# Weight-tile streaming: paired DMA loads into a six-slot raw ring from T_PAIRS on, with the gate bias row sharing the last slot

A Trainium2 kernel in raw Bass, reviewed for correctness before it was run.

## The reference

~~~python
import jax, jax.numpy as jnp
from jax import lax
import numpy as np
D_MODEL = 1024
BATCH = 1
SEQ = 512
DEPTH = 1
CHUNK = 64
MIX_WIDTH = D_MODEL
POOL_WIDTH = MIX_WIDTH // 2
POOL_WINDOWS = (2, 4, 8, 16)
POOL_GROUPS = len(POOL_WINDOWS)
POOL_GROUP_DIM = POOL_WIDTH // POOL_GROUPS
ATTN_WIDTH = MIX_WIDTH - POOL_WIDTH
HEAD_DIM = 64
N_Q_HEADS = ATTN_WIDTH // HEAD_DIM
N_KV_HEADS = 2
GQA_GROUP = N_Q_HEADS // N_KV_HEADS
KV_WIDTH = N_KV_HEADS * HEAD_DIM
WINDOW = 128
WINDOW_CHUNKS = max(1, int(round(WINDOW / CHUNK)))
IN_WIDTH = POOL_WIDTH + ATTN_WIDTH + 2 * KV_WIDTH
PEER_HEADS = 8
PEER_NKEYS = 128
PEER_EXPERTS = PEER_NKEYS * PEER_NKEYS
PEER_TOPK = 16
PEER_QDIM = 256
PEER_HALF = PEER_QDIM // 2
PEER_TOKEN_BLOCK = 128
PLE_DIM = 256
LN_EPS = 1e-5
DEEPNORM_ALPHA = (2.0 * DEPTH) ** 0.25
DEEPNORM_BETA = (8.0 * DEPTH) ** -0.25
kernel_name = "hybrid_pool_swa_peer_deepnorm"
def _layer_norm(x, g, b):
    xf = x.astype(jnp.float32)
    mu = jnp.mean(xf, axis=-1, keepdims=True)
    var = jnp.mean(jnp.square(xf - mu), axis=-1, keepdims=True)
    y = (xf - mu) * lax.rsqrt(var + LN_EPS)
    return (y * g.astype(jnp.float32) + b.astype(jnp.float32)).astype(x.dtype)
def _alibi_slopes(n):
    return np.array([2.0 ** (-8.0 * (h + 1) / n) for h in range(n)], dtype=np.float32)
def _pool_mixer(u, w_groups, scale):
    B, S, _ = u.shape
    ug = u.reshape(B, S, POOL_GROUPS, POOL_GROUP_DIM).astype(jnp.float32)
    cs = jnp.cumsum(ug, axis=1)
    pos1 = jnp.arange(1, S + 1).astype(jnp.float32)[None, :, None]
    outs = []
    for gi, w in enumerate(POOL_WINDOWS):
        c = cs[:, :, gi]
        lag = jnp.pad(c, ((0, 0), (w, 0), (0, 0)))[:, :S]
        cnt = jnp.minimum(pos1, float(w))
        outs.append((c - lag) / cnt - ug[:, :, gi])
    d = jnp.stack(outs, axis=2).astype(u.dtype)
    y = jnp.einsum('bsgc,gcd->bsgd', d, w_groups)
    return y.reshape(B, S, POOL_WIDTH) * scale
def _window_attention(q, k, v, sinks):
    B, S, _ = q.shape
    nc = S // CHUNK
    W = WINDOW_CHUNKS
    L = W * CHUNK
    qc = q.reshape(B, nc, CHUNK, N_KV_HEADS, GQA_GROUP, HEAD_DIM)
    def band(t):
        tc = t.reshape(B, nc, CHUNK, N_KV_HEADS, HEAD_DIM)
        tp = jnp.pad(tc, ((0, 0), (W - 1, 0), (0, 0), (0, 0), (0, 0)))
        return jnp.concatenate([tp[:, j:j + nc] for j in range(W)], axis=2)
    kb, vb = band(k), band(v)
    s = jnp.einsum('bcqkgd,bcskd->bckgqs', qc, kb).astype(jnp.float32) * (HEAD_DIM ** -0.5)
    q_pos = np.arange(CHUNK)[:, None]
    k_off = np.arange(L)[None, :] - (W - 1) * CHUNK
    dist = np.abs(q_pos - k_off).astype(np.float32)
    slopes = _alibi_slopes(N_Q_HEADS).reshape(N_KV_HEADS, GQA_GROUP)
    bias = jnp.asarray(-slopes[:, :, None, None] * dist[None, None])
    valid = (np.arange(nc)[:, None] - (W - 1) + np.arange(L)[None, :] // CHUNK) >= 0
    s = s + bias[None, None]
    s = jnp.where(jnp.asarray(valid)[None, :, None, None, None, :], s, -1e30)
    sink = sinks.astype(jnp.float32).reshape(N_KV_HEADS, GQA_GROUP)[None, None, :, :, None, None]
    m = jnp.maximum(jnp.max(s, axis=-1, keepdims=True), sink)
    e = jnp.exp(s - m)
    pr = e / (jnp.sum(e, axis=-1, keepdims=True) + jnp.exp(sink - m))
    o = jnp.einsum('bckgqs,bcskd->bcqkgd', pr.astype(v.dtype), vb)
    return o.reshape(B, S, ATTN_WIDTH)
def _peer(h, wq, subkeys, u_tab, v_tab):
    B, S, D = h.shape
    T = B * S
    K = PEER_TOPK
    xt = h.reshape(T, D)
    q = (xt @ wq).reshape(T, PEER_HEADS, 2, PEER_HALF).astype(jnp.float32)
    s = jnp.einsum('thpd,hpnd->thpn', q, subkeys.astype(jnp.float32))
    sv, si = lax.top_k(s, K)
    comb = (sv[:, :, 0, :, None] + sv[:, :, 1, None, :]).reshape(T, PEER_HEADS, K * K)
    cs, ci = lax.top_k(comb, K)
    ia = jnp.take_along_axis(si[:, :, 0], ci // K, axis=-1)
    ib = jnp.take_along_axis(si[:, :, 1], ci % K, axis=-1)
    idx = ia * PEER_NKEYS + ib
    g = jax.nn.softmax(cs, axis=-1).astype(h.dtype)
    nb = T // PEER_TOKEN_BLOCK
    def block(args):
        xb, eb, gb = args
        a = jnp.einsum('td,thkd->thk', xb, u_tab[eb])
        w = gb * jax.nn.gelu(a, approximate=False)
        return jnp.einsum('thk,thkd->td', w, v_tab[eb])
    out = lax.map(block, (xt.reshape(nb, PEER_TOKEN_BLOCK, D),
                          idx.reshape(nb, PEER_TOKEN_BLOCK, PEER_HEADS, K),
                          g.reshape(nb, PEER_TOKEN_BLOCK, PEER_HEADS, K)))
    return out.reshape(B, S, D)
def setup_inputs(seed: int = 0) -> dict:
    key = jax.random.key(seed)
    ks = jax.random.split(key, 24)
    f32 = jnp.float32
    D = D_MODEL
    nrm = lambda k, shape, sc: jax.random.normal(k, shape, f32) * sc
    return {
        "x": nrm(ks[0], (BATCH, SEQ, D), 1.0),
        "p": nrm(ks[1], (DEPTH, BATCH, SEQ, PLE_DIM), 1.0),
        "ln_in_g": 1.0 + nrm(ks[2], (D,), 0.02),
        "ln_in_b": nrm(ks[3], (D,), 0.02),
        "w_in": nrm(ks[4], (DEPTH, D, IN_WIDTH), D ** -0.5),
        "pool_w": nrm(ks[5], (DEPTH, POOL_GROUPS, POOL_GROUP_DIM, POOL_GROUP_DIM), POOL_GROUP_DIM ** -0.5),
        "pool_scale": 1.0 + nrm(ks[6], (DEPTH, POOL_WIDTH), 0.02),
        "attn_sinks": nrm(ks[7], (DEPTH, N_Q_HEADS), 0.5),
        "w_o": nrm(ks[8], (DEPTH, MIX_WIDTH, D), MIX_WIDTH ** -0.5 * DEEPNORM_BETA),
        "ln1_g": 1.0 + nrm(ks[9], (DEPTH, D), 0.02),
        "ln1_b": nrm(ks[10], (DEPTH, D), 0.02),
        "peer_wq": nrm(ks[11], (DEPTH, D, PEER_HEADS * PEER_QDIM), D ** -0.5),
        "peer_subkeys": nrm(ks[12], (DEPTH, PEER_HEADS, 2, PEER_NKEYS, PEER_HALF), PEER_HALF ** -0.5),
        "peer_u": nrm(ks[13], (DEPTH, PEER_EXPERTS, D), D ** -0.5),
        "peer_v": nrm(ks[14], (DEPTH, PEER_EXPERTS, D), DEEPNORM_BETA),
        "ple_w": nrm(ks[15], (DEPTH, PLE_DIM, D), PLE_DIM ** -0.5 * DEEPNORM_BETA),
        "ple_gate_w": nrm(ks[16], (DEPTH, D, D), D ** -0.5),
        "ple_gate_b": nrm(ks[17], (DEPTH, D), 0.01),
        "ln2_g": 1.0 + nrm(ks[18], (DEPTH, D), 0.02),
        "ln2_b": nrm(ks[19], (DEPTH, D), 0.02),
    }
def reference(x, p, ln_in_g, ln_in_b, w_in, pool_w, pool_scale, attn_sinks, w_o,
              ln1_g, ln1_b, peer_wq, peer_subkeys, peer_u, peer_v,
              ple_w, ple_gate_w, ple_gate_b, ln2_g, ln2_b):
    h = _layer_norm(x, ln_in_g, ln_in_b)
    s_q = POOL_WIDTH
    s_k = s_q + ATTN_WIDTH
    s_v = s_k + KV_WIDTH
    for i in range(DEPTH):
        z = h @ w_in[i]
        y_pool = _pool_mixer(z[..., :s_q], pool_w[i], pool_scale[i])
        y_attn = _window_attention(z[..., s_q:s_k], z[..., s_k:s_v], z[..., s_v:], attn_sinks[i])
        mix = jnp.concatenate([y_pool, y_attn], axis=-1) @ w_o[i]
        h = _layer_norm(DEEPNORM_ALPHA * h + mix, ln1_g[i], ln1_b[i])
        ffn = _peer(h, peer_wq[i], peer_subkeys[i], peer_u[i], peer_v[i])
        gate = jax.nn.sigmoid(h @ ple_gate_w[i] + ple_gate_b[i])
        ple = gate * (p[i] @ ple_w[i])
        h = _layer_norm(DEEPNORM_ALPHA * h + ffn + ple, ln2_g[i], ln2_b[i])
    return h
_drawn_inputs = setup_inputs
def setup_inputs(seed=0):
    import zlib
    import numpy as np
    out = dict(_drawn_inputs(seed))
    spreads = {}
    factors = {'pool_scale': 2.742,
     'attn_sinks': 18.644,
     'ple_gate_b': 57.938,
     'ln2_g': 8.472,
     'ln2_b': 8.285}
    for name, (base, spread) in spreads.items():
        noise = np.random.default_rng([zlib.crc32(name.encode()), seed]).standard_normal(out[name].shape)
        drawn = base * np.exp(spread * noise) if base else spread * noise
        out[name] = __import__('jax').numpy.asarray(drawn.astype(out[name].dtype))
    for name, factor in factors.items():
        out[name] = (out[name] * factor).astype(out[name].dtype)
    return out
~~~

## The kernel before

This version passed the check below.

Parts that the change does not touch are left out, as marked.

~~~python
from contextlib import ExitStack
import numpy as np
import concourse.bass as bass
from concourse import mybir
F32 = mybir.dt.float32
F16 = mybir.dt.float16
U32 = mybir.dt.uint32
ALU = mybir.AluOpType
ACT = mybir.ActivationFunctionType
AX = mybir.AxisListType
P = 128
D = 1024
T = 512
TT = T // P
ND = TT - 1
TD = ND * P
KD = D // P
HALF = 512
CHUNK = 64
HD = 64
NCH = T // CHUNK
PAIRS = 4
GROUPS = 4
WINDOWS = (2, 4, 8, 16)
PAD = 16
HEADS = 8
K = 16
NKEY = 128
N_IN, N_O, N_Q, N_G, N_U = 10, 8, 16, 8, 128
COLUMNS = ("k", "v", "q0", "q1", "u0", "q2", "u1", "q3", "u2", "u3")
IN_SBUF = {name: i + 1 for i, name in enumerate(COLUMNS)}
T_IN = 0
T_O = T_IN + N_IN
T_Q = T_O + N_O
T_G = T_Q + N_Q
T_U = T_G + N_G
AREA = 21500
RING = 4
SPLIT_AHEAD = 2
SELECT_AHEAD = 3
LOAD_AHEAD = 6
S_ACT = 16.0
S_W = 256.0
S_V = 16.0
S_G = 64.0
ALPHA = 2.0 ** 0.25
EPS = 1e-5
NEG = -1e30
LOWEST = -3.0e38
U_TOPK = 32
U_SOFTMAX = 8
U_GATES = TD // 8
U_KEPT = 8
POOL_FIRST, POOL_TILES = T_Q + SPLIT_AHEAD, N_Q + N_G + U_TOPK
SELECTION = ((0, 1, 0, TT), (1, 2, 2, 2), (3, 2, 2, 2), (5, 2, 2, 2), (7, 1, 2, 2),
             (1, 2, 0, 2), (3, 2, 0, 2), (5, 2, 0, 2), (7, 1, 0, 2))
LATTER_HALF = 5
LOWS_IN_WINDOW = (4, 2, 3, 1, 3, 1, 3, 2, 2, 0, 3, 2, 5, 4, 5, 4, 3, 3, 6)
DOTS_IN_UNIT = ((0, 0),) * 5 + ((0, 4), (4, 4), (4, 4), (4, 8))
assert len(LOWS_IN_WINDOW) == 2 * len(SELECTION) + 1 and len(DOTS_IN_UNIT) == len(SELECTION) and sum(LOWS_IN_WINDOW) == POOL_TILES
U_EARLY = U_TOPK + U_SOFTMAX + U_GATES + U_KEPT
N_BOTH = N_U - U_EARLY
T_BOTH = T_U + U_EARLY
T_LATE = T_BOTH + 2 * N_BOTH
N_LATE = U_EARLY
T_ALL = T_LATE + N_LATE
T_END = T_ALL - RING
STORED = (N_LATE - U_KEPT) // 4
EIGHTS = N_BOTH // 8
TOK = 32
GCH = TD // TOK
WIDE, NARROW = 4, 4
N_CAND = WIDE * K + (K - WIDE) * NARROW
HK = HEADS * K
ROW_RING = 8
TU = TD - TOK
EXTRA = TOK * HK // P
EXTRA_TILE, EXTRA_AT = TU // P, TU % P
FREE_SLOTS = 4
EARLY_SLOTS = 8
EARLY = sum(map(sum, DOTS_IN_UNIT))
KEPT_DOTS = 12
EIGHT_DOTS = (23, 23, 22)
EIGHT_SUMS = (24,)
LATE_SUMS = (10, 10, 10, 10, 10, 9, 9, 9, 9, 9, 9)
# ... lines 86 to 88 left out
BATCH = 16
VG = 4
GG = 8
FINAL_ORDER = (ND, *range(ND))
LAST_PIECES = ((2 * ND - 2, 0, HALF), (2 * ND - 1, HALF, HALF // 2), (2 * ND, HALF + HALF // 2, HALF // 2))
GAINS_BY_DVE, GAINS_BY_ACT = (0, 2, 4, 6, 7), (1, 3, 5)
LOWS_BY_DVE, LOWS_BY_POOL = (0, 1, 3, 5, 7), (2, 4, 6)
GATE_ORDER = (ND, *range(ND))
POOL_ADDS = ((), (0, 1, 2))
# ... lines 98 to 115 left out
    if n - EARLY >= ROW_RING:
        return n - ROW_RING
    return n - EARLY_SLOTS if n - EARLY < FREE_SLOTS else -1
class Tile:
    def __init__(self, c, k=0, it=0):
        self.c, self.k, self.it = c, k, it
        self.n = c + k * it if k else c
        self.slot = c % RING
        self.round = c // RING + (k // RING) * it if k else c // RING
    def plus(self, d):
        return Tile(self.c + d, self.k, self.it)
    @property
    def scale(self):
        is_v = self.c >= T_LATE - 2 or T_BOTH + 3 <= self.c and (self.c - T_BOTH) % 2 == 1
        return S_V if is_v else S_W
class Tally:
    def __init__(self, eng, sem):
        self.eng, self.sem, self.count, self.turns = eng, sem, 0, 0
    def mark(self, instruction):
# ... lines 135 to 145 left out
def layer(nc, tiles, u_rows, v_rows, x, ple_in, ple_w, norms, gate_b, small, pool_w, subkeys, alibi, ident, iota_oh, iota_k,
          out):
    gelu_dram = nc.dram_tensor("gelu_scratch", [STORED, P, VG, TD], F32, kind="Internal").ap()
    gates_dram = nc.dram_tensor("gates_scratch", [GCH, P, P, TOK], F32, kind="Internal").ap()
    with ExitStack() as ctx:
        def sb(name, shape, dt=F32):
            return ctx.enter_context(nc.sbuf_tensor(name, shape, dt))
        def sem(name):
            return ctx.enter_context(nc.semaphore(name))
        bank = ctx.enter_context(nc.psum_tensor("bank", [P, 8, HALF], F32))
        probe = bank[:, 4:6, :].rearrange("p a n -> p (a n)")
        raw = sb("raw", [P, RING, D])
        cut = sb("cut", [P, RING, 2, D], F16)
        hn = sb("hn", [P, TT, D])
        hT = sb("hT", [P, 2, KD, T], F16)
        norm_rows = sb("norm_rows", [P, 2, D])
        gate_b_row = sb("gate_b_row", [P, D])
        gain_scaled = sb("gain_scaled", [P, 2, KD])
        last_stats = sb("last_stats", [P, 6 * len(LAST_PIECES)])
        stats = sb("stats", [P, TT, 12])
        moments = sb("moments", [P, TT, 2])
        word = sb("word", [P, 1])
        window_word = sb("window_word", [P, 1])
        variance = sb("variance", [P, TT])
        std = sb("std", [P, TT])
        rstd = sb("rstd", [P, TT])
# ... lines 172 to 278 left out
        assert taken[0] <= AREA - 2 * D
        def halves_of(t):
            return cut_end[t.n - T_END] if isinstance(t.n, int) and t.n >= T_END else cut[:, t.slot]
        def free_slot(eng, t):
            if not (isinstance(t.n, int) and t.n >= T_END):
                at_least(eng, tile_used, t.n - RING + 1)
        def weight_halves(i, slot):
            end = N_BOTH + N_LATE - RING
            return weight_end[:, i - end] if isinstance(i, int) and i >= end else weight_cut[:, slot]
        ident_in, small_in, consts_in, tables_in, ple_loaded, subkeys_in, norms_in = (sem(n) for n in (
            "ident_in", "small_in", "consts_in", "tables_in", "ple_loaded", "subkeys_in", "norms_in"))
        x_in = [sem(f"x_in{t}") for t in range(TT)]
        tile_in = [sem(f"tile_in{s}") for s in range(RING)]
        hi_cut, lo_cut, tile_used = sem("hi_cut"), sem("lo_cut"), sem("tile_used")
        raw_scaled = sem("raw_scaled")
        columns_out = sem("columns_out")
        stats_done, rstd_done, norm_done = sem("stats_done"), sem("rstd_done"), sem("norm_done")
        shift_done, centred, rows_scaled = sem("shift_done"), sem("centred"), sem("rows_scaled")
        centred_first = sem("centred_first")
        turned, turned_hi, turned_lo = sem("turned"), sem("turned_hi"), sem("turned_lo")
        gained_by_dve, gained_by_act = sem("gained_by_dve"), sem("gained_by_act")
        first_lo_by_pool, gain_scaled_done = sem("first_lo_by_pool"), sem("gain_scaled_done")
        pads_zero, v_turned, v_band_done = sem("pads_zero"), sem("v_turned"), sem("v_band_done")
# ... lines 302 to 327 left out
            "experts_done", "final_sum", "final_done", "stored"))
        final_scaled, pool_final = sem("final_scaled"), sem("pool_final")
        dve_own = sem("dve_own")
        window_open = sem("window_open")
        extra_h_in, ones_done, probe_done = sem("extra_h_in"), sem("ones_done"), sem("probe_done")
        extra_turned, extra_gelu, extra_done = (sem(n) for n in ("extra_turned", "extra_gelu", "extra_done"))
        block = ctx.enter_context(nc.Block())
        @block.sync
        def _(sp):
            def load(t):
                at_least(sp, lo_cut, t.plus(1 - RING).n)
                src = tiles[t.n] if isinstance(t.n, int) else tiles[bass.ds(t.n, 1)].rearrange("a p n -> (a p) n")
                sp.dma_start(raw[:, t.slot, :], src).then_inc(tile_in[t.slot], 16)
            def store_gelu(group, slot, expert):
                sp.wait_ge(columns_out, N_IN + N_Q + 1 + expert)
                dst = gelu_dram[group, :, slot, :] if isinstance(group, int) else \
                    gelu_dram[bass.ds(group, 1), :, slot, :].rearrange("a p t -> (a p) t")
                sp.dma_start(dst, gelu_out[:, slot, :]).then_inc(gelu_stored[slot], 16)
            def load_gates(group, half):
                first = GG * group + U_EARLY if group < EIGHTS else GG * (group - EIGHTS)
                chunks = slice(GCH // 2 * half, GCH // 2 * (half + 1) - (1 if group == 0 and half else 0))
                at_least(sp, weight_done, GG * (group - 1))
# ... lines 350 to 356 left out
            def load_norms(stage):
                at_least(sp, norm_done, TT * stage)
                sp.dma_start(norm_rows[:], norms[stage].partition_broadcast(P)).then_inc(norms_in, 16)
            for t in range(TT):
                sp.dma_start(hn[:, t, :], x[t * P:(t + 1) * P, :]).then_inc(x_in[t], 16)
# ... lines 362 to 365 left out
            load(Tile(2))
            sp.dma_start(alibi_sb, alibi).then_inc(consts_in, 16)
            sp.dma_start(pool_w_sb, pool_w).then_inc(consts_in, 16)
            load(Tile(3))
            load_norms(0)
            sp.dma_start(ple_in_sb, ple_in).then_inc(ple_loaded, 16)
            sp.dma_start(ple_w_sb, ple_w).then_inc(ple_loaded, 16)
            sp.dma_start(iota_oh_sb[:], iota_oh).then_inc(tables_in, 16)
            sp.dma_start(iota_k_sb[:], iota_k).then_inc(tables_in, 16)
            sp.dma_start(gate_b_row[:], gate_b.partition_broadcast(P)).then_inc(tables_in, 16)
            for n in range(4, T_Q + RING):
                if n == T_O + 4:
                    load_norms(1)
                load(Tile(n))
            sp.wait_ge(resid_done, 8)
            sp.dma_start(subkeys_sb, subkeys).then_inc(subkeys_in, 16)
            sp.wait_ge(norm_done, 2 * TT - 1)
            for g in range(P // TOK):
                sp.dma_start(extra_h[g * TOK:(g + 1) * TOK, :],
# ... lines 385 to 398 left out
            def store_gates(chunk, s, target):
# ... lines 400 to 402 left out
                sp.dma_start(dst, gate_chunk[:, s]).then_inc(gates_stored[s], 16)
            def build_gates(it):
                for s in range(2):
                    for j in range(4):
                        c = e0 + 4 * s + j
                        load(Tile(T_U + c + LOAD_AHEAD, 8, it))
                        store_gelu(e0 // 4 + s + 2 * it, j, c + 8 * it)
                        if j == 1 and s == 1:
                            store_gates(2 * it, 0, 16 * it + 8)
                        if j == 1 and s == 0 and not (isinstance(it, int) and it == 0):
                            store_gates(2 * it - 1, 1, 16 * it)
            build_gates(0)
            with sp.Fori(1, U_GATES // 8) as it:
                build_gates(it)
            for c in range(U_EARLY - U_KEPT, U_EARLY):
                load(Tile(T_U + c + LOAD_AHEAD))
                if c == U_EARLY - U_KEPT + 1:
                    for s in range(2):
                        sp.wait_ge(gates_stored[s], 16 * (GCH // 2 - s))
                    load_gates(0, 0)
                    load_gates(0, 1)
                    store_gates(GCH - 1, 1, TD // 4)
# ... lines 425 to 472 left out
        def _(pool):
            own = Tally(pool, pool_own)
            def add_b(stage):
                for i in POOL_ADDS[stage]:
                    pool.wait_ge(centred, TT - 2 + i + 1)
                    at_least(pool, norm_done, TT * stage + i)
                    rows_t = hn[:, norm_order(stage)[i], :]
                    nc.gpsimd.tensor_tensor(rows_t, rows_t, norm_rows[:, 1, :], ALU.add).then_inc(norm_done, 1)
            for k in LOWS_BY_POOL:
                pool.wait_ge(turned_hi, k + 1)
                nc.gpsimd.tensor_tensor(hT[:, 1, k, :], x_turned[:, k, :], hT[:, 0, k, :],
                                        ALU.subtract).then_inc(first_lo_by_pool, 1)
            pool.wait_ge(norms_in, 16)
            pool.wait_ge(turned_lo, len(LOWS_BY_DVE))
            for t in range(TT):
                nc.gpsimd.tensor_tensor(hn[:, t, :], hn[:, t, :], norm_rows[:, 0, :], ALU.mult).then_inc(rows_scaled, 1)
                pool.wait_ge(rows_scaled, t + 1)
                nc.gpsimd.tensor_tensor(hn[:, t, :], hn[:, t, :], norm_rows[:, 1, :], ALU.add).then_inc(norm_done, 1)
            pool.wait_ge(pads_zero, 3)
            pool.wait_ge(consts_in, 16 * 2)
# ... lines 493 to 506 left out
                                                 ALU.mult))
                own.settle()
                nc.gpsimd.tensor_tensor(pool_d[:, g, :], pool_d[:, g, :], u[:, PAD:],
                                        ALU.subtract).then_inc(pool_d_done, 1)
            add_b(1)
            pool.wait_ge(lo_cut, POOL_FIRST)
            def pool_low(t):
                pool.wait_ge(hi_cut, t.n + 1)
                pool.wait_ge(tile_used, t.n - RING + 1)
                nc.gpsimd.tensor_tensor(cut[:, t.slot, 1, :], raw[:, t.slot, :], cut[:, t.slot, 0, :],
                                        ALU.subtract).then_inc(lo_cut, 1)
            def gather(n):
                table = u_rows if n < EXTRA + HK else v_rows
                ids = extra_id[:, n:n + 1] if n < EXTRA else expert_id[:, (n - EXTRA) % HK:(n - EXTRA) % HK + 1]
                at_least(pool, rows_used, row_before(n) + 1)
                nc.gpsimd.indirect_dma_start(
                    expert_rows[row_slot(n)], None, table,
                    bass.IndirectOffsetOnAxis(ap=ids, axis=0)
                ).then_inc(rows_in[row_slot(n)], 16)
# ... lines 526 to 550 left out
            for pair in range(U_GATES // 2):
                t = Tile(T_U + U_TOPK + U_SOFTMAX + 2 * pair + SPLIT_AHEAD)
                pool.wait_ge(onehot_done, pair + 1)
                pool.wait_ge(lo_cut, t.n)
                pool_low(t)
                for n in range(EARLY + ROW_RING + 2 * pair, EARLY + ROW_RING + 2 * pair + 2):
# ... lines 557 to 561 left out
            own.link(nc.gpsimd.tensor_tensor(hn[:, 0, :], hn[:, 0, :], norm_rows[:, 0, :], ALU.mult))
            nc.gpsimd.tensor_tensor(hn[:, 0, :], hn[:, 0, :], norm_rows[:, 1, :], ALU.add).then_inc(pool_final, 1)
            pool.wait_ge(centred, TT * 2 - 1)
            nc.gpsimd.tensor_tensor(hn[:, 1, :], hn[:, 1, :], norm_rows[:, 0, :], ALU.mult).then_inc(pool_final, 1)
        @block.tensor
        def _(pe):
# ... lines 568 to 575 left out
            def turn(stage, mine=range(2 * TT)):
                for i in mine:
                    t, kh = i // 2, i % 2
                    pe.wait_ge(norm_done, TT * stage + t + 1)
                    if stage:
                        pe.wait_ge(turned_hi, KD * stage + i - 3)
                        pe.wait_ge(turned_lo, len(LOWS_BY_DVE) + i - 3)
                    for k in range(4):
                        last = nc.tensor.transpose(bank[:, turn_bank(stage, i), k * P:(k + 1) * P],
# ... lines 585 to 602 left out
            def first_columns():
                dst = bank[:, 4, :]
                w = [[cut[:, Tile(0).slot, half, k * P:(k + 1) * P] for k in range(KD)] for half in range(2)]
                pe.wait_ge(lo_cut, 1)
                for k in range(KD):
                    pe.wait_ge(turned_hi, k + 1)
# ... lines 609 to 617 left out
            def second_columns():
                dst = bank[:, 5, :]
                w = [[cut[:, Tile(1).slot, half, k * P:(k + 1) * P] for k in range(KD)] for half in range(2)]
                pe.wait_ge(hi_cut, 2)
                for k in range(KD):
                    nc.tensor.matmul(dst, w[0][k], hT[:, 0, k, :], start=(k == 0), stop=False)
                    nc.tensor.matmul(dst, w[0][k], hT[:, 1, k, :], start=False, stop=False)
                pe.wait_ge(lo_cut, 2)
                for k in range(KD):
                    last = nc.tensor.matmul(dst, w[1][k], hT[:, 0, k, :], start=False, stop=(k == KD - 1))
                last.then_inc(tile_used, 1)
            def columns(t, index, parity, width=T, first_bank=4):
                pe.wait_ge(lo_cut, t.n + 1)
                at_least(pe, columns_out, index - 1)
                for k in range(KD):
# ... lines 633 to 638 left out
            def tokens(t, lhs, first, last_tile, count=None, token_tiles=TT, order=None):
                pe.wait_ge(lo_cut, t.n + 1)
                order = range(token_tiles) if order is None else order
                for tt in order:
# ... lines 643 to 776 left out
            ple_products(6)
            pe.wait_ge(turned_lo, len(LOWS_BY_DVE) + KD)
            pe.wait_ge(ple_out, 7)
            pe.wait_ge(subkeys_in, 16)
# ... lines 781 to 819 left out
            def gate_products(q, b):
# ... lines 821 to 824 left out
                for four in range(4):
# ... lines 826 to 833 left out
                    mm.then_inc(gates_prod, 1)
            def build_gates(it):
                for s in range(2):
                    for j in range(4):
# ... lines 838 to 887 left out
            for group in (range(RING), range(RING, 2 * RING)):
                for i in group:
                    pe.wait_ge(lo_cut, last[i].n + 1)
                    pe.wait_ge(weight_lo, first_weight + i + 1)
                    mm = last_products(i, 0, both_halves(0))
                if i == 2 * RING - 1:
                    mm.then_inc(experts_done, 1)
                for i in group:
                    mm = last_products(i, 1, both_halves(1))
            mm.then_inc(experts_done, 1)
            for piece in LAST_PIECES:
                for i in range(2 * RING):
                    mm = last_products(i, ND - 1, (piece,))
                mm.then_inc(experts_done, 1)
        @block.scalar
        def _(act):
            def split_hi(t):
                act.wait_ge(tile_in[t.slot], 16 * (t.round + 1))
                free_slot(act, t)
                nc.scalar.activation(halves_of(t)[:, 0, :], raw[:, t.slot, :], ACT.Copy,
                                     scale=t.scale).then_inc(hi_cut, 1)
            def scale_and_split_hi(t, later=None):
                act.wait_ge(tile_in[t.slot], 16 * (t.round + 1))
                nc.scalar.activation(raw[:, t.slot, :], raw[:, t.slot, :], ACT.Copy,
                                     scale=S_W).then_inc(raw_scaled, 1)
                act.wait_ge(raw_scaled, t.n - POOL_FIRST + 1 if later is None else POOL_TILES + later + 1)
                act.wait_ge(tile_used, t.n - RING + 1)
                nc.scalar.activation(cut[:, t.slot, 0, :], raw[:, t.slot, :], ACT.Copy).then_inc(hi_cut, 1)
            def take_ple(first):
                for b in (first, first + 1):
                    act.wait_ge(ple_prod, b + 1)
                    nc.scalar.activation(ple_sb[:, b, :], bank[:, 4 + b % 2, :], ACT.Copy).then_inc(ple_out, 1)
            def turn_hi(stage, mine=range(2 * TT)):
                for i in mine:
                    t, kh = i // 2, i % 2
                    act.wait_ge(turned, KD * stage + i + 1)
                    nc.scalar.activation(hT[:, 0, 4 * kh:4 * kh + 4, t * P:(t + 1) * P],
                                         bank[:, turn_bank(stage, i), :].rearrange("p (k t) -> p k t", k=4), ACT.Copy,
                                         scale=S_ACT).then_inc(turned_hi, 1)
            def take(n, dst):
                act.wait_ge(tile_used, n + 1)
                nc.scalar.activation(dst, bank[:, 4 + n % 2, :], ACT.Copy,
                                     scale=1 / (S_W * S_ACT)).then_inc(columns_out, 1)
            def exponentials(m):
                act.wait_ge(max_done, m + 1)
# ... lines 933 to 938 left out
            def take_probs_T(m):
                act.wait_ge(probs_turned, m + 1)
                at_least(act, pv_done, m - 1)
                nc.scalar.activation(probs_T[:, m % 2, :], bank[:, 2 + m % 2, :], ACT.Copy).then_inc(probs_T_done, 1)
            def take_o(j):
                act.wait_ge(pv_done, 2 * j + 2)
                nc.scalar.activation(mixT[:, 0, j, :], bank[:, 6 + j % 2, :], ACT.Copy,
                                     scale=S_ACT).then_inc(o_hi, 1)
            def first_root(batch):
                cols = slice(2 * batch, 2 * batch + 2)
                act.wait_ge(stats_done, batch + 1)
                nc.scalar.activation(std[:, cols], variance[:, cols], ACT.Sqrt).then_inc(rstd_done, 1)
            def first_centre(t):
                act.wait_ge(shift_done, 1 + t // 2)
                nc.scalar.activation(hn[:, t, :], hn[:, t, :], ACT.Identity, bias=shift[:, t:t + 1],
                                     scale=rstd[:, t:t + 1]).then_inc(centred_first if t < 2 else centred, 1)
            def mix_root(t):
                act.wait_ge(stats_done, norm_batch(1, t) + 1)
                nc.scalar.activation(std[:, t:t + 1], variance[:, t:t + 1], ACT.Sqrt).then_inc(rstd_done, 1)
            def mix_scale(t):
                act.wait_ge(shift_done, norm_batch(1, t) + 1)
                nc.scalar.activation(hn[:, t, :], hn[:, t, :], ACT.Copy, scale=rstd[:, t:t + 1]).then_inc(centred, 1)
            def take_y(g):
                act.wait_ge(pool_prod, g + 1)
                act.wait_ge(scale_done, 1)
                nc.scalar.activation(mixT[:, 0, PAIRS + g, :], bank[:, 2 + g % 2, :], ACT.Copy,
                                     scale=pool_scale_s[:, g:g + 1]).then_inc(y_hi, 1)
            def gain(k):
                act.wait_ge(turned, k + 1)
                nc.scalar.activation(x_turned[:, k, :], bank[:, turn_bank(0, k), :], ACT.Identity,
                                     bias=gain_scaled[:, 1, k:k + 1],
                                     scale=gain_scaled[:, 0, k:k + 1]).then_inc(gained_by_act, 1)
            def gained_hi(k):
                by_act = k in GAINS_BY_ACT
                order = GAINS_BY_ACT if by_act else GAINS_BY_DVE
                act.wait_ge(gained_by_act if by_act else gained_by_dve, order.index(k) + 1)
                nc.scalar.activation(hT[:, 0, k, :], x_turned[:, k, :], ACT.Copy).then_inc(turned_hi, 1)
            first_root(0)
            first_centre(0)
# ... lines 978 to 1003 left out
            for c in range(2):
                nc.scalar.activation(v_band[:, 4 * c:4 * c + 4, :],
                                     bank[:, 6 + c, :].rearrange("p (a b) -> p a b", a=4),
                                     ACT.Copy).then_inc(v_band_done, 1)
            split_hi(Tile(5))
            exponentials(0)
# ... lines 1010 to 1086 left out
            for i, tt in enumerate(GATE_ORDER):
# ... lines 1088 to 1091 left out
                for b in (2 * tt, 2 * tt + 1):
                    nc.scalar.activation(ple_gate[:, b, :], bank[:, b, :], ACT.Copy,
                                         scale=1 / (S_W * S_ACT)).then_inc(gate_lin, 1)
            act.wait_ge(extra_h_in, 16 * (P // TOK))
            act.wait_ge(gate_lin, 2 * TT)
            nc.scalar.activation(probe, extra_h, ACT.Copy).then_inc(probe_done, 1)
            def gelu(t, slot, group=None, used=None, kept=None):
                act.wait_ge(tile_used, t.n + 1)
# ... lines 1100 to 1106 left out
                nc.scalar.activation(dst[:, 0:TU], bank[:, 6 + slot % 2, 0:TU], ACT.Gelu,
                                     scale=1 / (S_W * S_ACT)).then_inc(columns_out, 1)
            for j in range(4):
                scale_and_split_hi(Tile(T_U + j + SELECT_AHEAD))
# ... lines 1111 to 1120 left out
            for j in range(U_SOFTMAX):
                t = Tile(T_U + U_TOPK + j)
                split_hi(t.plus(SPLIT_AHEAD))
                if j == 1:
# ... lines 1125 to 1127 left out
                    nc.scalar.activation(extra_w, extra_w, ACT.Gelu).then_inc(extra_gelu, 1)
                    nc.scalar.activation(probe, hn[:, ND, :], ACT.Copy).then_inc(probe_done, 1)
                if j in (3, 5):
                    for tt in (j - 3, j - 2):
                        act.wait_ge(gate_biased, tt + 1)
                        nc.scalar.activation(ple_gate[:, 2 * tt:2 * tt + 2, :], ple_gate[:, 2 * tt:2 * tt + 2, :],
                                             ACT.Sigmoid).then_inc(gate_sig, 1)
                gelu(t, j % 4, (U_TOPK + j) // 4)
            for w in range(2):
                act.wait_ge(rows_turned, w + 1)
                nc.scalar.activation(rows[:, w, :], bank[:, w, 0:TD], ACT.Copy).then_inc(rows_idx, 1)
            def stage(q, b):
                at_least(act, onehot_done, q - 1)
                nc.scalar.activation(staged[:, b],
                                     rows[:, :, bass.ds(BATCH * q, BATCH)].unsqueeze(3).to_broadcast([P, 4, BATCH, 2]),
                                     ACT.Copy).then_inc(staged_done, 1)
            def take_gates(q, b, s, chunk_round):
                for four in range(4):
# ... lines 1146 to 1149 left out
                    nc.scalar.activation(gate_chunk[:, s, :, first:first + 4].rearrange("p n t -> p t n"),
                                         bank[:, four, :].rearrange("p (t n) -> p t n", t=4),
                                         ACT.Copy).then_inc(gates_out, 1)
            def build_gates(it, last=False):
                for s in range(2):
                    for j in range(4):
# ... lines 1156 to 1168 left out
            nc.scalar.activation(staged[:, 0], rows[:, :, 0:BATCH].unsqueeze(3).to_broadcast([P, 4, BATCH, 2]),
                                 ACT.Copy).then_inc(staged_done, 1)
            build_gates(0)
            for it in range(1, U_GATES // 8 - 1):
# ... lines 1173 to 1175 left out
            for j in range(U_KEPT):
# ... lines 1177 to 1179 left out
                if j == 3:
                    act.wait_ge(gates_stored[0], 16 * (GCH // 2))
                    act.wait_ge(gates_out, TD // 4)
                    nc.scalar.activation(gates_in[:, 0, GCH - 1], gate_chunk[:, 1, U_EARLY:U_EARLY + GG, :],
                                         ACT.Copy).then_inc(gates_copied, 1)
            def weight_high(i, slot, last_use):
                act.wait_ge(weight_done, i + 1)
                if last_use is not None:
                    act.wait_ge(tile_used, last_use + 1)
                nc.scalar.activation(weight_halves(i, slot)[:, 0, :], weight[:, slot, :],
                                     ACT.Copy).then_inc(weight_hi, 1)
            for i in range(2):
                split_hi(Tile(T_BOTH + i + SPLIT_AHEAD))
# ... lines 1193 to 1207 left out
                        continue
                    split_hi(t.plus(SPLIT_AHEAD))
                    weight_high(i + 1, (p + 1) % RING, None if no_use else v_tile(i + 1 - RING))
                    if isinstance(i, int) and i + 2 < VG:
                        gelu(t, (p + 2) % VG, STORED)
                    else:
                        gelu(t, (p + 2) % VG, used=i + 2 - VG + 1)
                    split_hi(t.plus(1 + SPLIT_AHEAD))
            both(0)
            with act.Fori(1, len(EIGHT_DOTS)) as e:
                both(e)
            act.wait_ge(dots_done, 1)
            nc.scalar.activation(dots[:], dots[:], ACT.Gelu).then_inc(dots_gelu, 1)
            for e in range(len(EIGHT_DOTS), EIGHTS):
                both(e)
            def late(e, end=False):
                fixed = isinstance(e, int)
                for v in range(8):
                    t = Tile(T_LATE + 8 * e + v) if fixed else Tile(T_LATE + v, 8, e)
# ... lines 1227 to 1232 left out
            def final_root(i):
                t = norm_order(2)[i]
                act.wait_ge(stats_done, norm_batch(2, i) + 1)
                nc.scalar.activation(std[:, t:t + 1], variance[:, t:t + 1], ACT.Sqrt).then_inc(rstd_done, 1)
            def final_normal(i):
                t = norm_order(2)[i]
                act.wait_ge(shift_done, norm_batch(2, 0) + i)
                nc.scalar.activation(hn[:, t, :], hn[:, t, :], ACT.Identity, bias=shift[:, t:t + 1],
                                     scale=rstd[:, t:t + 1]).then_inc(centred, 1)
            with act.Fori(0, N_LATE // 8 - 1) as e:
                late(e)
            late(N_LATE // 8 - 1, True)
            for i in (1, 2):
                final_root(i)
                final_normal(i)
            final_root(TT - 1)
        @block.vector
        def _(dve):
            own = Tally(dve, dve_own)
            def split_lo(t):
                dve.wait_ge(hi_cut, t.n + 1)
                free_slot(dve, t)
                nc.vector.scalar_tensor_tensor(out=halves_of(t)[:, 1, :], in0=raw[:, t.slot, :], scalar=t.scale,
                                               in1=halves_of(t)[:, 0, :], op0=ALU.mult,
                                               op1=ALU.subtract).then_inc(lo_cut, 1)
            def turn_lo(stage):
                for i in range(2 * TT):
                    t, kh = i // 2, i % 2
                    dve.wait_ge(turned_hi, KD * stage + i + 1)
                    nc.vector.scalar_tensor_tensor(
                        out=hT[:, 1, 4 * kh:4 * kh + 4, t * P:(t + 1) * P],
                        in0=bank[:, turn_bank(stage, i), :].rearrange("p (k t) -> p k t", k=4), scalar=S_ACT,
# ... lines 1265 to 1468 left out
            def open_window(number):
                at_least(dve, window_open, number)
                nc.vector.memset(window_word[:], 0.0).then_inc(window_open, 1)
            def top_k(unit, first_head, heads, first_tile, tiles):
                n = heads * tiles
                rows_k = lambda a: a[:, 0:2 * n * K].rearrange("p (r k) -> p r k", k=K)
# ... lines 1475 to 1548 left out
            nc.vector.memset(gelu_out[:, :, TU:], 1.0).then_inc(ones_done, 1)
            dve.wait_ge(tables_in, 16 * 3)
            for unit, where in enumerate(SELECTION):
                top_k(unit, *where)
            dve.wait_ge(rows_used, EXTRA)
            nc.vector.transpose(extra_w, extra_dots).then_inc(extra_turned, 1)
            e_view = picked[:, 2].rearrange("p t (h k) -> p (t h) k", k=K)
            own.link(nc.vector.tensor_copy(e_sum, e_view[:, :, 0]))
            nc.vector.tensor_tensor(e_view, e_view, e_sum.unsqueeze(2).to_broadcast([P, TT * HEADS, K]),
                                    ALU.subtract).then_inc(gate_shift, 1)
            nc.vector.memset(gelu_kept[:, :, TU:], 1.0).then_inc(ones_done, 1)
            def add_gate_b(tt):
                dve.wait_ge(gate_lin, 2 * GATE_ORDER.index(tt) + 2)
                gate_t = ple_gate[:, 2 * tt:2 * tt + 2, :].rearrange("p a n -> p (a n)")
                nc.vector.tensor_tensor(gate_t, gate_t, gate_b_row[:], ALU.add).then_inc(gate_biased, 1)
            softmax_tiles = [Tile(T_U + U_TOPK + SPLIT_AHEAD + j) for j in range(U_SOFTMAX)]
            add_gate_b(0)
            add_gate_b(1)
            dve.wait_ge(lo_cut, POOL_FIRST + POOL_TILES)
            split_lo(softmax_tiles[0])
            split_lo(softmax_tiles[1])
            dve.wait_ge(gate_exp, 1)
            own.link(nc.vector.tensor_reduce(e_sum, e_view, AX.X, ALU.add))
            own.link(nc.vector.reciprocal(e_inv, e_sum))
# ... lines 1573 to 1609 left out
            def onehots(q, b):
# ... lines 1611 to 1619 left out
                nc.vector.tensor_tensor(
                    pairs(onehot_parts[:, b]),
                    onehot[:, 2].rearrange("p t (n d) -> p t n d", d=2).unsqueeze(1).to_broadcast(shape),
                    cols[1], ALU.mult).then_inc(onehot_done, 1)
            def build_gates(it):
                for s in range(2):
                    for j in range(4):
# ... lines 1627 to 1630 left out
                        if j % 2:
                            t = Tile(T_U + c + SPLIT_AHEAD + 8 * it)
                            dve.wait_ge(lo_cut, t.n)
                            split_lo(t)
                    if it == 0 and s == 0:
# ... lines 1636 to 1816 left out
def _tables():
# ... lines 1818 to 1821 left out
    alibi = np.tile(-slopes[None, :, None] * dist[:, None, :], (2, 1, 1)).astype(np.float32)
# ... lines 1823 to 1827 left out
def kernel(x, p, ln_in_g, ln_in_b, w_in, pool_w, pool_scale, attn_sinks, w_o, ln1_g, ln1_b, peer_wq,
# ... lines 1829 to 1847 left out
    v = a(peer_v)[0].reshape(P, N_U, D).transpose(1, 0, 2)
    turns = np.stack([u[U_EARLY + 2:], v[U_EARLY:-2]], axis=1).reshape(-1, P, D)
    tiles = np.concatenate([by_columns(w_in, N_IN), by_rows(w_o), by_columns(a(peer_wq)[0], N_Q),
                            by_rows(a(ple_gate_w)[0]), u[:U_EARLY + 2], turns, v[-2:], v[:U_EARLY]])
    order = [m // 2 + 4 * (m % 2) for m in range(8)]
    small = np.concatenate([
        np.broadcast_to(a(attn_sinks)[0][order][None, :], (P, 8)),
        a(pool_scale)[0].reshape(GROUPS, P).T, counts, a(ln_in_g).reshape(KD, P).T, a(ln_in_b).reshape(KD, P).T], axis=1)
    arrays = {
        "tiles": c(tiles),
        "u_rows": c(a(peer_u)[0]),
        "v_rows": c(a(peer_v)[0]),
        "x": c(a(x).reshape(T, D)),
        "ple_in": c(a(p).reshape(T, 2, P).transpose(2, 1, 0)),
        "ple_w": c(a(ple_w)[0].reshape(2, P, D).transpose(1, 0, 2)),
        "norms": c(np.stack([a(ln_in_g), a(ln_in_b), a(ln1_g)[0], a(ln1_b)[0], a(ln2_g)[0],
                             a(ln2_b)[0]]).reshape(3, 2, D)),
        "gate_b": c(a(ple_gate_b)[0]),
        "small": c(small),
# ... lines 1867 to 1874 left out
    args = [nc.dram_tensor(f"{n}_dram", v_.shape, mybir.dt.from_np(v_.dtype), kind="ExternalInput").ap()
            for n, v_ in arrays.items()]
    out = nc.dram_tensor("out_dram", [T, D], F32, kind="ExternalOutput").ap()
# ... lines 1878 to 1881 left out
~~~

## The change

From tile `T_PAIRS` (88) on, weight tiles are loaded two at a time, so that one DMA moves 8 KiB of contiguous data per partition instead of 4 KiB. The host interleaves each pair of tiles to match. `raw` grows to three pairs of slots, each with its own semaphore in `pair_in`, and the gate bias row occupies the sixth slot until the gate has been biased. Loops whose tile numbers were registers are unrolled so that slots and pairs are known at build time.

~~~diff
--- before.py
+++ after.py
@@ -64,8 +64,11 @@
 T_LATE = T_BOTH + 2 * N_BOTH
 N_LATE = U_EARLY
 T_ALL = T_LATE + N_LATE
 T_END = T_ALL - RING
+T_PAIRS = T_U + U_TOPK + U_SOFTMAX + LOAD_AHEAD
+PAIR_RING = 3
+assert T_PAIRS % RING == 0 and (T_ALL - T_PAIRS) % 2 == 0
 STORED = (N_LATE - U_KEPT) // 4
 EIGHTS = N_BOTH // 8
 TOK = 32
 GCH = TD // TOK
@@ -121,8 +124,16 @@
         self.c, self.k, self.it = c, k, it
         self.n = c + k * it if k else c
         self.slot = c % RING
         self.round = c // RING + (k // RING) * it if k else c // RING
+    @property
+    def raw_slot(self):
+        if self.k or self.n < T_PAIRS:
+            return self.slot
+        return (self.n - T_PAIRS) % (2 * PAIR_RING)
+    @property
+    def pair(self):
+        return (self.n - T_PAIRS) // 2
     def plus(self, d):
         return Tile(self.c + d, self.k, self.it)
     @property
     def scale(self):
@@ -153,14 +164,14 @@
         def sem(name):
             return ctx.enter_context(nc.semaphore(name))
         bank = ctx.enter_context(nc.psum_tensor("bank", [P, 8, HALF], F32))
         probe = bank[:, 4:6, :].rearrange("p a n -> p (a n)")
-        raw = sb("raw", [P, RING, D])
+        raw = sb("raw", [P, 2 * PAIR_RING, D])
         cut = sb("cut", [P, RING, 2, D], F16)
         hn = sb("hn", [P, TT, D])
         hT = sb("hT", [P, 2, KD, T], F16)
         norm_rows = sb("norm_rows", [P, 2, D])
-        gate_b_row = sb("gate_b_row", [P, D])
+        gate_b_row = raw[:, 2 * PAIR_RING - 1, :]
         gain_scaled = sb("gain_scaled", [P, 2, KD])
         last_stats = sb("last_stats", [P, 6 * len(LAST_PIECES)])
         stats = sb("stats", [P, TT, 12])
         moments = sb("moments", [P, TT, 2])
@@ -288,8 +299,9 @@
         ident_in, small_in, consts_in, tables_in, ple_loaded, subkeys_in, norms_in = (sem(n) for n in (
             "ident_in", "small_in", "consts_in", "tables_in", "ple_loaded", "subkeys_in", "norms_in"))
         x_in = [sem(f"x_in{t}") for t in range(TT)]
         tile_in = [sem(f"tile_in{s}") for s in range(RING)]
+        pair_in = [sem(f"pair_in{s}") for s in range(PAIR_RING)]
         hi_cut, lo_cut, tile_used = sem("hi_cut"), sem("lo_cut"), sem("tile_used")
         raw_scaled = sem("raw_scaled")
         columns_out = sem("columns_out")
         stats_done, rstd_done, norm_done = sem("stats_done"), sem("rstd_done"), sem("norm_done")
@@ -333,12 +345,26 @@
         extra_turned, extra_gelu, extra_done = (sem(n) for n in ("extra_turned", "extra_gelu", "extra_done"))
         block = ctx.enter_context(nc.Block())
         @block.sync
         def _(sp):
+            def load_pair(t):
+                if t.pair >= PAIR_RING:
+                    sp.wait_ge(lo_cut, t.n - 2 * PAIR_RING + 2)
+                elif 2 * t.pair < RING:
+                    sp.wait_ge(lo_cut, T_PAIRS - RING + 2 * t.pair + 2)
+                else:
+                    sp.wait_ge(gate_biased, TT)
+                src = tiles[t.n:t.n + 2].rearrange("a p n -> (a p n)").rearrange("(p x) -> p x", p=P)
+                sp.dma_start(raw[:, t.raw_slot:t.raw_slot + 2, :].rearrange("p a n -> p (a n)"),
+                             src).then_inc(pair_in[t.pair % PAIR_RING], 16)
             def load(t):
+                if isinstance(t.n, int) and t.n >= T_PAIRS:
+                    if (t.n - T_PAIRS) % 2 == 0:
+                        load_pair(t)
+                    return
                 at_least(sp, lo_cut, t.plus(1 - RING).n)
                 src = tiles[t.n] if isinstance(t.n, int) else tiles[bass.ds(t.n, 1)].rearrange("a p n -> (a p) n")
-                sp.dma_start(raw[:, t.slot, :], src).then_inc(tile_in[t.slot], 16)
+                sp.dma_start(raw[:, t.raw_slot, :], src).then_inc(tile_in[t.slot], 16)
             def store_gelu(group, slot, expert):
                 sp.wait_ge(columns_out, N_IN + N_Q + 1 + expert)
                 dst = gelu_dram[group, :, slot, :] if isinstance(group, int) else \
                     gelu_dram[bass.ds(group, 1), :, slot, :].rearrange("a p t -> (a p) t")
@@ -371,9 +397,9 @@
             sp.dma_start(ple_in_sb, ple_in).then_inc(ple_loaded, 16)
             sp.dma_start(ple_w_sb, ple_w).then_inc(ple_loaded, 16)
             sp.dma_start(iota_oh_sb[:], iota_oh).then_inc(tables_in, 16)
             sp.dma_start(iota_k_sb[:], iota_k).then_inc(tables_in, 16)
-            sp.dma_start(gate_b_row[:], gate_b.partition_broadcast(P)).then_inc(tables_in, 16)
+            sp.dma_start(gate_b_row, gate_b.partition_broadcast(P)).then_inc(tables_in, 16)
             for n in range(4, T_Q + RING):
                 if n == T_O + 4:
                     load_norms(1)
                 load(Tile(n))
@@ -410,10 +436,9 @@
                         if j == 1 and s == 1:
                             store_gates(2 * it, 0, 16 * it + 8)
                         if j == 1 and s == 0 and not (isinstance(it, int) and it == 0):
                             store_gates(2 * it - 1, 1, 16 * it)
-            build_gates(0)
-            with sp.Fori(1, U_GATES // 8) as it:
+            for it in range(U_GATES // 8):
                 build_gates(it)
             for c in range(U_EARLY - U_KEPT, U_EARLY):
                 load(Tile(T_U + c + LOAD_AHEAD))
                 if c == U_EARLY - U_KEPT + 1:
@@ -512,9 +537,9 @@
             pool.wait_ge(lo_cut, POOL_FIRST)
             def pool_low(t):
                 pool.wait_ge(hi_cut, t.n + 1)
                 pool.wait_ge(tile_used, t.n - RING + 1)
-                nc.gpsimd.tensor_tensor(cut[:, t.slot, 1, :], raw[:, t.slot, :], cut[:, t.slot, 0, :],
+                nc.gpsimd.tensor_tensor(cut[:, t.slot, 1, :], raw[:, t.raw_slot, :], cut[:, t.slot, 0, :],
                                         ALU.subtract).then_inc(lo_cut, 1)
             def gather(n):
                 table = u_rows if n < EXTRA + HK else v_rows
                 ids = extra_id[:, n:n + 1] if n < EXTRA else expert_id[:, (n - EXTRA) % HK:(n - EXTRA) % HK + 1]
@@ -900,20 +925,25 @@
                     mm = last_products(i, ND - 1, (piece,))
                 mm.then_inc(experts_done, 1)
         @block.scalar
         def _(act):
+            def arrived(t):
+                if isinstance(t.n, int) and t.n >= T_PAIRS:
+                    act.wait_ge(pair_in[t.pair % PAIR_RING], 16 * (t.pair // PAIR_RING + 1))
+                else:
+                    act.wait_ge(tile_in[t.slot], 16 * (t.round + 1))
             def split_hi(t):
-                act.wait_ge(tile_in[t.slot], 16 * (t.round + 1))
+                arrived(t)
                 free_slot(act, t)
-                nc.scalar.activation(halves_of(t)[:, 0, :], raw[:, t.slot, :], ACT.Copy,
+                nc.scalar.activation(halves_of(t)[:, 0, :], raw[:, t.raw_slot, :], ACT.Copy,
                                      scale=t.scale).then_inc(hi_cut, 1)
             def scale_and_split_hi(t, later=None):
-                act.wait_ge(tile_in[t.slot], 16 * (t.round + 1))
-                nc.scalar.activation(raw[:, t.slot, :], raw[:, t.slot, :], ACT.Copy,
+                arrived(t)
+                nc.scalar.activation(raw[:, t.raw_slot, :], raw[:, t.raw_slot, :], ACT.Copy,
                                      scale=S_W).then_inc(raw_scaled, 1)
                 act.wait_ge(raw_scaled, t.n - POOL_FIRST + 1 if later is None else POOL_TILES + later + 1)
                 act.wait_ge(tile_used, t.n - RING + 1)
-                nc.scalar.activation(cut[:, t.slot, 0, :], raw[:, t.slot, :], ACT.Copy).then_inc(hi_cut, 1)
+                nc.scalar.activation(cut[:, t.slot, 0, :], raw[:, t.raw_slot, :], ACT.Copy).then_inc(hi_cut, 1)
             def take_ple(first):
                 for b in (first, first + 1):
                     act.wait_ge(ple_prod, b + 1)
                     nc.scalar.activation(ple_sb[:, b, :], bank[:, 4 + b % 2, :], ACT.Copy).then_inc(ple_out, 1)
@@ -1213,9 +1243,9 @@
                     else:
                         gelu(t, (p + 2) % VG, used=i + 2 - VG + 1)
                     split_hi(t.plus(1 + SPLIT_AHEAD))
             both(0)
-            with act.Fori(1, len(EIGHT_DOTS)) as e:
+            for e in range(1, len(EIGHT_DOTS)):
                 both(e)
             act.wait_ge(dots_done, 1)
             nc.scalar.activation(dots[:], dots[:], ACT.Gelu).then_inc(dots_gelu, 1)
             for e in range(len(EIGHT_DOTS), EIGHTS):
@@ -1238,9 +1268,9 @@
                 t = norm_order(2)[i]
                 act.wait_ge(shift_done, norm_batch(2, 0) + i)
                 nc.scalar.activation(hn[:, t, :], hn[:, t, :], ACT.Identity, bias=shift[:, t:t + 1],
                                      scale=rstd[:, t:t + 1]).then_inc(centred, 1)
-            with act.Fori(0, N_LATE // 8 - 1) as e:
+            for e in range(N_LATE // 8 - 1):
                 late(e)
             late(N_LATE // 8 - 1, True)
             for i in (1, 2):
                 final_root(i)
@@ -1251,9 +1281,9 @@
             own = Tally(dve, dve_own)
             def split_lo(t):
                 dve.wait_ge(hi_cut, t.n + 1)
                 free_slot(dve, t)
-                nc.vector.scalar_tensor_tensor(out=halves_of(t)[:, 1, :], in0=raw[:, t.slot, :], scalar=t.scale,
+                nc.vector.scalar_tensor_tensor(out=halves_of(t)[:, 1, :], in0=raw[:, t.raw_slot, :], scalar=t.scale,
                                                in1=halves_of(t)[:, 0, :], op0=ALU.mult,
                                                op1=ALU.subtract).then_inc(lo_cut, 1)
             def turn_lo(stage):
                 for i in range(2 * TT):
@@ -1559,9 +1589,9 @@
             nc.vector.memset(gelu_kept[:, :, TU:], 1.0).then_inc(ones_done, 1)
             def add_gate_b(tt):
                 dve.wait_ge(gate_lin, 2 * GATE_ORDER.index(tt) + 2)
                 gate_t = ple_gate[:, 2 * tt:2 * tt + 2, :].rearrange("p a n -> p (a n)")
-                nc.vector.tensor_tensor(gate_t, gate_t, gate_b_row[:], ALU.add).then_inc(gate_biased, 1)
+                nc.vector.tensor_tensor(gate_t, gate_t, gate_b_row, ALU.add).then_inc(gate_biased, 1)
             softmax_tiles = [Tile(T_U + U_TOPK + SPLIT_AHEAD + j) for j in range(U_SOFTMAX)]
             add_gate_b(0)
             add_gate_b(1)
             dve.wait_ge(lo_cut, POOL_FIRST + POOL_TILES)
@@ -1853,9 +1883,10 @@
     small = np.concatenate([
         np.broadcast_to(a(attn_sinks)[0][order][None, :], (P, 8)),
         a(pool_scale)[0].reshape(GROUPS, P).T, counts, a(ln_in_g).reshape(KD, P).T, a(ln_in_b).reshape(KD, P).T], axis=1)
     arrays = {
-        "tiles": c(tiles),
+        "tiles": c(np.concatenate([tiles[:T_PAIRS], tiles[T_PAIRS:].reshape(-1, 2, P, D).transpose(0, 2, 1, 3).reshape(
+            -1, P, D)])),
         "u_rows": c(a(peer_u)[0]),
         "v_rows": c(a(peer_v)[0]),
         "x": c(a(x).reshape(T, D)),
         "ple_in": c(a(p).reshape(T, 2, P).transpose(2, 1, 0)),
~~~

## The check

The check is the build for the chip, then a run in the instruction-level simulator with its race detector on. The run must end, and the outputs must be finite and agree with the reference within bounds. The ways it can end:

A. it passes
B. a data race: two accesses to the same memory (SBUF, PSUM or DRAM) that nothing orders, a PSUM bank conflict among them
C. a semaphore race: a wait that different increments can meet, or an increment or clear that is not ordered with a wait and can change what the wait sees
D. deadlock or hang: instructions wait on each other for ever, whether the build finds the cycle, the simulator stops, or the run times out
E. NaN or inf turns up in an output or on the way
F. wrong values: finite, but they differ from the reference by more than the check allows
G. a read of memory that was never written or still holds another tile's data, or an access out of bounds
H. the build refuses the kernel: no space, an operand or instruction that the hardware rules do not allow, or a check of the builder such as low-precision accumulation
I. the chip stops the program with an error

## The review, before the run

Constants: `T_U` = 42, `T_PAIRS` = 88, `T_BOTH` = 138, `T_LATE` = 202, `T_ALL` = 298. That leaves 210 paired tiles, or 105 pairs. Both conditions of the new assert hold.

**Checked and found safe**
- Host layout: `reshape(-1, 2, P, D).transpose(0, 2, 1, 3)` puts both rows of a partition side by side. The flat `(p x)` view of the DMA source reads exactly that.
- `pair_in[pair % 3]` against `16 * (pair // 3 + 1)`: pair p+3 is issued only after `lo_cut` has passed both tiles of pair p. Two increments on one semaphore therefore never overlap.
- `lo_cut` waits with the intended six-slot ring: pair 0 waits for 86 (tiles 84 and 85), pair 1 for 88 (tiles 86 and 87), later pairs for n-4 (tiles n-6 and n-5). All are right.
- Gate bias row in slot 5: `add_gate_b` increments `gate_biased` four times, and pair 2 waits for `TT`.
- `late` uses `Tile(T_LATE + 8 * e + v)` when `e` is an int, so `k` is 0 and `raw_slot` is correct.
- SBUF grows by a net 4 KiB per partition. The remaining room is not visible, but the bias row was folded in to save space.
- Deadlock: the tighter waits of pairs 0 and 1 need only tiles 85 and 87 cut. Nothing visible in that path needs the later loads.

**Least trusted: `raw_slot` for the loads inside `build_gates` on SP**

The property begins `if self.k or self.n < T_PAIRS: return self.slot`. It treats any nonzero `k` as a register tile. SP's `build_gates` now runs in a Python `for`, but its unchanged line is still `load(Tile(T_U + c + LOAD_AHEAD, 8, it))`.

There `k` = 8 while `n` is a plain int. `load` sees `isinstance(t.n, int) and t.n >= T_PAIRS` and enters `load_pair`. `t.pair` comes from `n` and is right, but `t.raw_slot` returns `c % 4`.

With c starting at 40, the destinations are:

| tiles | pair | SP writes slots | slots at `(n-88) % 6` |
|---|---|---|---|
| 88, 89 | 0 | 0, 1 | 0, 1 |
| 90, 91 | 1 | 2, 3 | 2, 3 |
| 92, 93 | 2 | 0, 1 | 4, 5 |
| 94, 95 | 3 | 2, 3 | 0, 1 |

DVE uses `Tile(T_U + c + SPLIT_AHEAD + 8 * it)` and Pool uses `Tile(T_U + U_TOPK + U_SOFTMAX + 2 * pair + SPLIT_AHEAD)`. Both have `k` = 0, so they read the last column. The hidden ACT tiles cannot repair this, because the writer already disagrees with two readers.

What orders pair 2's write to slots 0 and 1 against tiles 88 and 89? Its own wait is only `sp.wait_ge(gate_biased, TT)`, satisfied in the softmax stage. Earlier in SP's order are `lo_cut` ≥ 88, which covers tiles up to 87, and `store_gelu` for expert 43, which waits for `columns_out` ≥ 70. Expert 43 is tile 85, and with `SPLIT_AHEAD` = 2 ACT has then split only up to about tile 87.

So the DMA may overwrite slot 0 while ACT, then Pool, reads tile 88 there. Slot 1 has the same conflict with tile 89. Nothing orders it after pair 0's DMA either: the Trainium skill's page "DMA: Bandwidth & Descriptors" says that DMAs on one queue are not ordered in their writes without a semaphore wait.

Pair 3 repeats the fault. It waits for `lo_cut` ≥ 90 and then overwrites slots 2 and 3, which hold tiles 90 and 91 not yet cut.

A second consequence comes later. Pool reads tile 92 from slot 4, which has never been written, and DVE reads tile 93 from slot 5, which holds the gate bias. That would give wrong weights. Those reads wait for pair 2's arrival, and the unordered write belongs to that same DMA, so the race should be reported first.

Chances: A 2%, B 74%, C 2%, D 2%, E 5%, F 4%, G 9%, H 2%, I 0%.

Forecast: B.

## The result

The version failed with a data race.

~~~text
RaceCondition: Single-core race (core 0)
WRITE(raw) without proper synchronization with prior op WRITE(raw) which is Activation instruction #359, but this WRITE is only synchronized with Activation instructions through #354. The current op is SDMA packets on HWDGE queue of SP (qSPDynamicHW) engines 0,1,2,3,4,5,6,7,8,9,10,11,12,13,14,15 (#154 on engine 0).
Prior Instruction I-7235 : ACT Activation wait:S[pair_in0]>=16 out=[dt.float32@raw_set:[[6144, 128], [1, 1024]]] in=[dt.float32@raw_set:[[6144, 128], [1, 1024]], 0, 256, 0] func=ActivationFunctionType.Copy  update:S[raw_scaled]++1
Current Instruction I-292 :  SP DMACopy wait:S[gate_biased]>=4 out=[dt.float32@raw_set:[[6144, 128], [1, 2048]]] in=[dt.float32@tiles_dram_set+12058624:[[2048, 128], [1, 2048]]] queue=qSPDynamicHW mode=Copy oob_is_err=True cce_op=AluOpType.bypass single_packet=False ant_dge_precooked=True  update:S[pair_in2]+=16
~~~

## The repair

A later version passed the same check. Against the failing version:

~~~diff
--- before.py
+++ after.py
@@ -121,19 +121,19 @@
     return n - EARLY_SLOTS if n - EARLY < FREE_SLOTS else -1
 class Tile:
     def __init__(self, c, k=0, it=0):
         self.c, self.k, self.it = c, k, it
         self.n = c + k * it if k else c
         self.slot = c % RING
         self.round = c // RING + (k // RING) * it if k else c // RING
     @property
     def raw_slot(self):
-        if self.k or self.n < T_PAIRS:
+        if not isinstance(self.n, int) or self.n < T_PAIRS:
             return self.slot
         return (self.n - T_PAIRS) % (2 * PAIR_RING)
     @property
     def pair(self):
         return (self.n - T_PAIRS) // 2
     def plus(self, d):
         return Tile(self.c + d, self.k, self.it)
     @property
     def scale(self):
~~~

## Why

**The fault.** The `raw_slot` property decides whether a tile belongs to the old four-slot layout:

`if self.k or self.n < T_PAIRS:`
`    return self.slot`

It takes a nonzero `k` to mean a tile whose number sits in a register. SP's `build_gates` now runs under `for it in range(U_GATES // 8)`, but it still calls `load(Tile(T_U + c + LOAD_AHEAD, 8, it))`. There `k` is 8 while `n` is a plain int. `load` tests `isinstance(t.n, int) and t.n >= T_PAIRS` and takes the pair path, while `raw_slot` takes the old path and returns `c % RING`. The two tests disagree about the same tile.

**The arithmetic of the message.** `T_PAIRS` is 42 + 32 + 8 + 6 = 88.
- The source offset is 12058624. One tile holds 128 × 1024 = 131072 elements, so the DMA loads tile 92, the first of pair 2. `update:S[pair_in2]+=16` and `wait:S[gate_biased]>=4` agree with that.
- Its destination is `raw_set` at offset 0 with 2048 elements per partition, which is slots 0 and 1. That is 92 % 4 = 0, where (92 - 88) % 6 = 4 was needed.
- The prior instruction waits for `pair_in0` ≥ 16, writes slot 0 in place and increments `raw_scaled`. It is the first activation of `scale_and_split_hi` on tile 88.

**Why nothing orders them.** `load_pair` gives pair 2 only `sp.wait_ge(gate_biased, TT)`. That wait is meant for the last user of slot 5, the gate bias row, and says nothing about slots 0 and 1. Earlier SP waits do not help: pair 1 waits for `lo_cut` ≥ 88, which covers tiles through 87. The tool puts the limit at Activation #354, and the scaling of tile 88 is #359.

**The repair.** Its single changed line is `if not isinstance(self.n, int) or self.n < T_PAIRS:`. It asks the same question as `load` and `arrived`: is `n` known at build time? The load of tiles 92 and 93 then goes to slots 4 and 5, for which the `gate_biased` wait is right. Slots 0 and 1 are next loaded by pair 3. That load waits for `lo_cut` ≥ 94 - 6 + 2 = 90, so tiles 88 and 89 have been cut. Each low cut waits for `hi_cut`, so the wait also covers the scaling by ACT. Tiles with a register `n` still return `self.slot`.

This cures the fault. It adds no wait; it restores the placement that the existing waits were written for. The same line also corrects later pairs loaded through this loop, such as pair 3, which the failing version put in slots 2 and 3 over tiles 90 and 91. No line of the repair is unrelated.

**Not settled.** The run stopped at the first race. That Pool would have read tile 92 from slot 4, which no load had filled by then, and DVE tile 93 from the slot of the gate bias, follows from their visible `Tile(...)` calls with `k` = 0 but was not run. ACT's tile constructions in its `build_gates` are left out, so whether ACT computed slot 4 or slot 0 for tile 92 in the failing version is open.

## On a chip

It would do harm on a chip: the DMA can overwrite tile 88 while ACT is scaling it, since by the Trainium skill's page "Trainium Architecture — The Big Picture" the engines run in parallel and synchronize only through semaphores, and no wait before this DMA covers the scaling of tile 88. By the code, Pool and DVE would also read tiles 92 and 93 from slots that the loads of those tiles did not fill, which gives wrong weights whatever the timing. Neither was run on a chip.

## The review in hindsight

The forecast was right, and it found the cause. The deciding step was to notice that SP's loop had become a Python `for` while its line `load(Tile(T_U + c + LOAD_AHEAD, 8, it))` kept `k` = 8, and then to tabulate slots for the writer and the readers. The table's row for pair 2, with the `gate_biased` wait named below the table, is the instruction in the message, down to slots 0 and 1.

One detail was incomplete. The review wrote that the DMA may overwrite slot 0 "while ACT, then Pool, reads tile 88 there". The reported conflict is write against write: `scale_and_split_hi` has `raw[:, t.raw_slot, :]` as both output and input in its first activation. The letter does not depend on this.

## What to carry to other kernels

When a register loop is unrolled into a Python loop, look for every test that used the old loop form as a sign, such as a nonzero stride, and check that all such tests sort the same object the same way. When a buffer's slot rule changes, tabulate tile against slot separately for the loader and for each reader, across the first tiles of the new scheme. A wait written for one slot need not cover another, so check each load's wait against the slot that the code really computes.
